# A change to a kernel

A Trainium2 kernel in Tile. Each change is traced through the code before it is run; then its result is given, and at the end why.

## The inputs

From the reference program:

~~~python
D_MODEL = 1024
BATCH = 1
SEQ = 256
DEPTH = 2
HEAD_DIM = 64
HEADS_A = 8
VDIM_A = 2 * HEAD_DIM
WIDTH_A = HEADS_A * VDIM_A
DILATED_GROUPS = ((128, 1), (512, 4), (2048, 16))
N_GROUPS_B = 3
HEADS_PER_GROUP_B = 4
HEADS_B = N_GROUPS_B * HEADS_PER_GROUP_B
WIDTH_B = HEADS_PER_GROUP_B * HEAD_DIM
D_FF = 4 * D_MODEL
ROPE_THETA = 500000.0
ROT_FRACTION = 4
Q_BLOCK = 128
EPS = 1e-6
NEG_INF = -1e30
Q_A_COLS = HEADS_A * 2 * HEAD_DIM
K_A_COLS = HEADS_A * 2 * HEAD_DIM
V_A_COLS = HEADS_A * VDIM_A
QKV_B_COLS = HEADS_B * HEAD_DIM
GATE_COLS = 2 * D_MODEL
IN_COLS = Q_A_COLS + K_A_COLS + V_A_COLS + 3 * QKV_B_COLS + GATE_COLS
IN_SPLITS = (
    Q_A_COLS,
    Q_A_COLS + K_A_COLS,
    Q_A_COLS + K_A_COLS + V_A_COLS,
    Q_A_COLS + K_A_COLS + V_A_COLS + QKV_B_COLS,
    Q_A_COLS + K_A_COLS + V_A_COLS + 2 * QKV_B_COLS,
    Q_A_COLS + K_A_COLS + V_A_COLS + 3 * QKV_B_COLS,
)
DEPTH_2 = 1
CTX_LEN = 256
GRID_W = 64
HY_WIDTH = 512
HY_BANDS = 16
def setup_inputs(seed=0):
    out = dict(first_inputs(seed))
    for name, value in second_inputs(seed + 1).items():
        if name != "x":
            out[name + "_2"] = value
    return out
def setup_inputs(seed=0):
    import zlib
    import numpy as np
    out = dict(_drawn_inputs(seed))
    spreads = {}
    factors = {'norm_mix_g': 6.361,
     'qk_gain_a': 8.0,
     'lambda_a': 5.119,
     'subln_g_a': 4.854,
     'qk_gain_b': 8.0,
     'gate_bias': 8.0,
     'norm2_post_2': 4.232,
     'hy_conv_b_2': 33.172,
     'hy_ffn_b1_2': 24.168,
     'hy_ffn_b2_2': 30.2,
     'hy_freq_2': 64.0,
     'rw_w_up_2': 2.823,
     'rw_ln_g_2': 50.43,
     'rw_ln_b_2': 200.0,
     'norm1_pre_2': 3.863,
     'norm1_post_2': 6.365,
     'hy_ffn_w1_2': 8.0,
     'hy_ffn_w2_2': 8.0,
     'hy_ffn_w3_2': 8.0,
     'rw_a0_2': 4.477,
     'rw_r_k_2': 2.817,
     'rw_k_k_2': 3.422}
    for name, (base, spread) in spreads.items():
        noise = np.random.default_rng([zlib.crc32(name.encode()), seed]).standard_normal(out[name].shape)
        drawn = base * np.exp(spread * noise) if base else spread * noise
        out[name] = jnp.asarray(drawn.astype(out[name].dtype))
    for name, factor in factors.items():
        out[name] = (out[name] * factor).astype(out[name].dtype)
    return out
~~~

## The kernel

This version passes the check below. Parts that the changes do not touch are left out, as marked.

~~~python
import math
from contextlib import ExitStack
import numpy as np
import concourse.bass as bass
import concourse.tile as tile
from concourse import mybir
from concourse.masks import make_identity
FT = mybir.dt.float32
FR = mybir.dt.float32r
I32 = mybir.dt.int32
AF = mybir.ActivationFunctionType
OP = mybir.AluOpType
AX = mybir.AxisListType
PSUM = bass.MemoryType.PSUM
D = 1024
S = 256
HA = 8
DH = 64
KT = D // 128
TWO_PI = 2.0 * math.pi
EPS = 1e-6
NPAIR = 13
PICKS = (0, 1, 4)
SLOTW = 1024
SPARE = 4
# ... lines 26 to 28 left out
    def __init__(self, v, tag):
        self.v, self.tag = v, tag
    def __getitem__(self, i):
        return self.v[i]
class Halves:
    def __init__(self, parts, per):
        self.parts, self.per = parts, per
    def __getitem__(self, i):
        p, k = i[0], i[1]
        if isinstance(k, slice):
            a, b = k.start, k.stop
            assert a // self.per == (b - 1) // self.per
            return self.parts[a // self.per][(p, slice(a % self.per, a % self.per + b - a)) + tuple(i[2:])]
        return self.parts[k // self.per][(p, k % self.per) + tuple(i[2:])]
class Stream:
    def __init__(self, g, chunks, rooms, ahead, whole):
        self.g, self.chunks, self.rooms, self.ahead = g, chunks, rooms, ahead
        self.retired = set()
        self.whole, self.used = whole, None
        self.raw = {}
        self.loaded = 0
        self.asides = [c for c, ch in enumerate(chunks) if not ch[3]]
        self.order = [(c, i) for c, ch in enumerate(chunks) if ch[3] for i in range(len(ch[3]))]
        self.split_pos = 0
        self.take_pos = 0
        self.parts = {}
    def pump_loads(self, most=-1):
        g = self.g
        while most and self.loaded < len(self.chunks) and self.rooms:
            key, ap, shape, _, _ = self.chunks[self.loaded]
            k, n = shape
            room = self.rooms.pop(0)
            t = (g.early if room == "wraw3" else g.wraw).tile([128, 2048], FT, name=room, tag=room)
            v = t[:, :k * n].rearrange("p (k n) -> p k n", k=k)
            g.nc.sync.dma_start(v, ap)
            self.raw[self.loaded] = v, room
            self.loaded += 1
            most -= 1
    def pump_splits(self):
        g = self.g
        nc = g.nc
        while self.split_pos < len(self.order) and self.split_pos < self.take_pos + self.ahead:
# ... lines 71 to 80 left out
            hl = g.wsp.tile([128, 2, 1024], FR, name="whl", tag="whl")
# ... lines 82 to 89 left out
    def free(self, c):
        room = self.raw.pop(c)[1]
        if room not in self.retired:
            self.rooms.append(room)
        self.pump_loads()
    def serve(self, upto):
        while self.asides and self.asides[0] < upto:
            c = self.asides.pop(0)
            self.chunks[c][4](self.raw[c][0])
            self.free(c)
# ... lines 100 to 114 left out
    def __init__(self, I, load):
        self.load = load
        self.aps = []
        for e in range(16):
            for n in ("exp_w1_2", "exp_w3_2"):
                w = I[n][0, e].rearrange("(k p) n -> k p n", p=128)
                self.aps += [w[k] for k in range(8)]
            w = I["exp_w2_2"][0, e].rearrange("(m p j) n -> m p (j n)", p=128, j=2)
            self.aps += [w[m] for m in range(8)]
        self.full, self.pos, self.back = [], 0, 0
    def more(self, rooms):
        for r in rooms:
            self.fill(r)
    def fill(self, room):
        if self.pos < len(self.aps):
            t = room[0]()
            self.load(t, self.aps[self.pos])
            self.full.append((t, room))
            self.pos += 1
        else:
            room[1]()
    def take(self):
        return self.full[0][0]
    def done(self):
        room = self.full.pop(0)[1]
        if self.back:
            self.back -= 1
            room[1]()
        else:
            self.fill(room)
def _linspace(a, b, n):
    f = np.float32
    step = (np.arange(n, dtype=f) / f(n - 1)).astype(f)
    o = (f(a) * (f(1) - step) + f(b) * step).astype(f)
    o[-1] = f(b)
    return o
# ... lines 151 to 185 left out
def vectors():
    v = [("c", "c", None, 8), ("c_2", "c_2", None, 8), ("c_ctx_2", "c_ctx_2", None, 8)]
    for l in range(2):
        v += [(f"ada_b{l}", "ada_b", l, 48), (f"g_mix{l}", "norm_mix_g", l, 8), (f"g_mlp{l}", "norm_mlp_g", l, 8),
              (f"gate_b{l}", "gate_bias", l, 16), (f"subln{l}", "subln_g_a", l, 1), (f"qka{l}", "qk_gain_a", l, 2),
              (f"qkb{l}", "qk_gain_b", l, 2)]
    for n, w in (("mod_b", 48), ("norm1_pre", 8), ("norm1_post", 8), ("norm2_pre", 8), ("norm2_post", 8), ("hy_conv_w", 36),
                 ("hy_conv_b", 12), ("hy_bias", 4), ("rw_mu", 28), ("rw_w0", 8), ("rw_a0", 8), ("rw_k_k", 4), ("rw_k_a", 4),
                 ("rw_r_k", 4), ("rw_ln_g", 4), ("rw_ln_b", 4), ("hy_ffn_b1", 1), ("hy_ffn_b2", 1), ("hy_freq", 1)):
        v.append((n, n + "_2", None, w))
    return v
def lay_out(inputs):
    arrays = dict(inputs)
    cols = []
    for _, n, part, w in vectors():
# ... lines 201 to 203 left out
        if a.shape[-1] == 64 and a.size == 64 * w:
            a = np.tile(a.reshape(w, 64), 2)
# ... lines 206 to 211 left out
def build(tc, I, out):
    nc = tc.nc
    with ExitStack() as es:
        g = Ctx()
        g.nc, g.tc = nc, tc
        g.cp = es.enter_context(tc.tile_pool(name="cp", bufs=1))
        g.wraw = es.enter_context(tc.tile_pool(name="wrawp", bufs=1))
        g.wsp = es.enter_context(tc.tile_pool(name="wspp", bufs=3))
        g.act = es.enter_context(tc.tile_pool(name="act", bufs=1))
        g.wk = es.enter_context(tc.tile_pool(name="wk", bufs=2))
        g.dram = es.enter_context(tc.tile_pool(name="dram", bufs=2, space=bass.MemoryType.DRAM))
        g.ps = es.enter_context(tc.tile_pool(name="ps", bufs=2, space=PSUM))
        early = es.enter_context(ExitStack())
        g.early = early.enter_context(tc.tile_pool(name="early", bufs=1))
        def late():
            early.close()
            return es.enter_context(tc.tile_pool(name="late", bufs=1))
        g.late = late
        _build(g, I, out)
def _build(g, I, out):
    nc, tc, cp, act, wk = g.nc, g.tc, g.cp, g.act, g.wk
    uid = [0]
    def pst(tag, dt=FT):
        uid[0] += 1
        return g.ps.tile([128, 512], dt, name=f"{tag}{uid[0]}", tag=tag, bufs={"mm": 3, "x": 4, "g": 1}[tag])
    def const(name, shape, dt=FT, pool=cp):
        return pool.tile(shape, dt, name=name, tag=name)
    class Pair:
        def __init__(self, tag, pool, width=2):
            self.tag, self.pool, self.width = tag, pool, width
            self.used, self.freed, self.tile, self.dt = set(), [0] * width, None, None
        def new(self, dt=FT):
            uid[0] += 1
            self.tile = self.pool.tile([128, self.width * SLOTW], dt, name=f"{self.tag}_{uid[0]}", tag=self.tag)
            self.dt = dt
            return self.tile
    pairs = [Pair(f"s{i}", act) for i in range(NPAIR)]
    clock = [0]
    def slot(name, shape, dt=FT, newest=False):
        n = int(np.prod(shape[1:]))
        assert n <= SLOTW, (name, shape)
        free = [(q.freed[h] if q.used else max(q.freed), i, h) for i, q in enumerate(pairs) for h in range(q.width)
                if h not in q.used and (not q.used or q.dt == dt)]
        halves = [f for f in free if pairs[f[1]].used]
        _, i, h = (max if newest else min)(halves if halves and sum(not q.used for q in pairs) <= SPARE else free)
        q = pairs[i]
        if not q.used:
            q.new(dt)
        q.used.add(h)
        v = q.tile[:shape[0], SLOTW * h:SLOTW * h + n]
        if len(shape) > 2:
            ax = "abcde"[:len(shape) - 1]
            v = v.rearrange(f"p ({' '.join(ax)}) -> p {' '.join(ax)}", **{a: d for a, d in zip(ax[1:], shape[2:])})
        return Slot(v, (q, h))
    def drop(*ts):
        for t in ts:
            q, h = t.tag
            q.used.remove(h)
            clock[0] += 1
            q.freed[h] = clock[0]
    SLOTS = {"t1": 5, "t2": 8, "small": 16}
    def wt(name, shape, dt=FT):
        uid[0] += 1
        n = int(np.prod(shape[1:]))
        tag = "small" if n <= 32 else "t1" if n <= 256 else "t2"
        assert n <= 516, (name, shape)
        return wk.tile(shape, dt, name=f"{name}_{uid[0]}", tag=tag, bufs=SLOTS[tag])
    def mm(*a, **k):
        nc.tensor.matmul(*a, **k)
    def mm3(o, wh, wl, xh, xl, start, stop, **kw):
        mm(o, wh, xh, start=start, stop=False, **kw)
        mm(o, wh, xl, start=False, stop=False, **kw)
        mm(o, wl, xh, start=False, stop=stop, **kw)
    def tall(w):
        return w.rearrange("(k p) n -> p k n", p=128)
    def by_tile(key, w, c0, c1):
        v = tall(w)
        return [(key, v[:, :, a:min(a + 256, c1)], (KT, min(a + 256, c1) - a),
                 [(0, KT, j, j + 128) for j in range(0, min(a + 256, c1) - a, 128)], None) for a in range(c0, c1, 256)]
    def by_rows(key, w, a, b):
        v = tall(w)
        step = 1024 // (b - a)
        return [(key, v[:, k0:k0 + 2 * step, a:b], (2 * step, b - a), [(k, k + step, 0, b - a) for k in (0, step)], None)
                for k0 in range(0, KT, 2 * step)]
    def by_fours(key, w):
        v = tall(w)
        return [(key, v[:, :, a:a + 512], (4, 512), [(0, 4, 0, 256), (0, 4, 256, 512)], None) for a in (0, 512)]
    mods = [const(f"mod{i}", [128, 48, 1 + i // 2]) for i in range(3)]
    def modulation(m, i):
# ... lines 301 to 303 left out
        def use(k):
            def f(w):
# ... lines 306 to 312 left out
                if k == 1:
                    st["a"] = g.early.tile([128, 512], FT, name=f"gacc{m}{i}", tag="gacc")
# ... lines 315 to 332 left out
    def among(main, asides):
        asides = [ch for a in asides for ch in modulation(*a)]
        out, n = [], 0
        for i, ch in enumerate(main):
            while n * len(main) < (i + 0.5) * len(asides):
                out.append(asides[n])
                n += 1
            out.append(ch)
        return out
# ... lines 342 to 355 left out
    def mlp_chunks(l):
        up = tall(I["w_mlp_up"][l])
        dn = I["w_mlp_down"][l].rearrange("(c k p) n -> c p k n", p=128, k=4)
        o = []
        for c in range(9):
            if c < 8:
                for a in range(512 * c, 512 * c + 512, 256):
                    o.append((("up", l), up[:, :, a:a + 256], (KT, 256), [(0, KT, 0, 128), (0, KT, 128, 256)], None))
            if c:
                for a in (0, 512):
                    o.append((("dn", l), dn[c - 1, :, :, a:a + 512], (4, 512), [(0, 4, 0, 256), (0, 4, 256, 512)], None))
        return o
# ... lines 368 to 383 left out
    ident = const("ident", [128, 128])
# ... lines 385 to 393 left out
    for name, _, _, w in vectors():
# ... lines 395 to 400 left out
        hs = [slot("mod0w", [128, 2, 512]) for _ in range(2)]
# ... lines 402 to 422 left out
    def cond(name, names):
        t = const(name, [128, KT, 32], pool=g.early)
        nc.vector.memset(t, 0.0)
        for i, n in enumerate(names):
            nc.scalar.activation(t[:, :, i:i + 1], col[n][:, :, None], AF.Silu)
        return t
    conds = [cond("cond1", ["c"]), cond("cond2", ["c_2", "c_ctx_2"])]
    def mod0_steps(n):
        for _ in range(n):
            hs = mod0w.pop(0)
            mod0.pop(0)[4]([hs[j // 2][:, j % 2] for j in range(4)])
            drop(*hs)
# ... lines 435 to 450 left out
    def whole_gains(l):
        for ab in "ab":
            for r in (0, 64):
                nc.vector.memset(col[f"qk{ab}{l}"][r:r + 16, :], 1.0)
# ... lines 455 to 466 left out
        nc.scalar.activation(cos_t, angr, AF.Sin, scale=0.5)
# ... lines 468 to 490 left out
        nc.vector.tensor_reduce(lams, lamp, axis=AX.X, op=OP.add)
# ... lines 492 to 502 left out
    def others():
# ... lines 504 to 520 left out
        yield
    def rsq(ss, scale, add):
        sh = list(ss.shape)
        u, y = wt("ru", sh), wt("ry", sh)
        nc.vector.tensor_scalar(u, ss, scale, add, op0=OP.mult, op1=OP.add)
        nc.gpsimd.tensor_tensor(y, u, nhalf[:sh[0]].to_broadcast(sh), op=OP.pow)
        return y
    class Sums:
        def __init__(self):
            self.p, self.n = pst("x"), 0
        def add2(self, x):
            sq = wt("sq", [128, 2, S])
            nc.scalar.activation(sq, x, AF.Square)
            for j in range(2):
                q = 32 * (self.n % 4)
                mm(self.p[q:q + 32, :S], ones[:, 0:32], sq[:, j], start=self.n < 4, stop=self.n >= 4)
                self.n += 1
        def rs(self, scale):
            part = wt("part", [128, S])
            nc.scalar.copy(part, self.p[:, :S])
            p = pst("x")
            for t in range(2):
                mm(p[:, t:t + 1], part[:, 128 * t:128 * t + 128], ones[:, 0:1], start=True, stop=True)
            return rsq(p[:, 0:2], scale / 32, EPS)
    def squares(x):
        ss = Sums()
        for k in range(0, KT, 2):
            ss.add2(x[:, k:k + 2])
        return ss
    def on_all(rs):
        p = pst("x")
        for t in range(2):
            dg = wt("dg", [128, 128])
            nc.vector.tensor_scalar(dg, ident, rs[:, t:t + 1], None, op0=OP.mult)
            mm(p[:, 128 * t:128 * t + 128], ones, dg, start=True, stop=True)
        return p[:, :S]
    def rms_bcast(x):
        return on_all(squares(x).rs(1.0 / D))
    def split(dst_h, dst_l, src):
        nc.scalar.copy(dst_h, src)
        nc.vector.tensor_sub(dst_l, src, dst_h.bitcast(FT))
    def halves(name, dt=FT):
        return Halves([slot(name, [128, 4, S], dt) for _ in range(2)], 4)
    def modulate(x, mul, add, exact=None, rs=None):
# ... lines 565 to 568 left out
        for k2 in range(0, KT, 2):
# ... lines 570 to 572 left out
            for k in range(2):
                m, a = mul[:, k2 + k:k2 + k + 1], add[:, k2 + k:k2 + k + 1]
                nc.scalar.activation(hH[:, k2 + k], xr[:, k], AF.Identity, scale=m, bias=a)
                if k < 0:
                    nc.scalar.activation(xn[:, k], xr[:, k], AF.Identity, scale=m, bias=a)
                else:
                    nc.vector.tensor_scalar(xn[:, k], xr[:, k], m, a, op0=OP.mult, op1=OP.add)
            nc.vector.tensor_sub(hL[:, k2:k2 + 2], xn, hH[:, k2:k2 + 2].bitcast(FT))
        return hH, hL
    def dropall(*hs):
        for h in hs:
            drop(*h.parts)
    def wst(key, xh, xl, nk, tiles, finish, per=1, outer=False, bank="mm"):
        for j0 in range(0, tiles, 2):
            p = pst(bank)
            nj = min(2, tiles - j0)
            if j0 == 0 and outer:
                w = [ws.piece(key) for _ in range(2 // per)]
                for k in range(nk):
                    for j in range(2):
                        cs = slice(128 * (j % per), 128 * (j % per) + 128)
                        wh, wl = (q[:, k, cs] for q in w[j // per])
                        mm3(p[:, 256 * j:256 * j + 256], wh, wl, xh[:, k], xl[:, k],
                            k == 0 and j == 0, k == nk - 1, skip_group_check=True)
                yield
                yield
            for j in range(0 if j0 or not outer else 2, nj):
                if j % per == 0:
                    wh, wl = ws.piece(key)
                for k in range(nk):
                    cs = slice(128 * (j % per), 128 * (j % per) + 128)
                    if wl is None:
                        mm(p[:, 256 * j:256 * j + 256], wh[:, k, cs], xh[:, k], start=k == 0, stop=k == nk - 1)
# ... lines 606 to 610 left out
    def alternate(gens):
        gens = list(gens)
        while gens:
            for g_ in list(gens):
                if next(g_, run) is run:
                    gens.remove(g_)
                else:
                    yield
    def staggered(gens, lag):
        live, i = [], 0
        gens = list(gens)
        while gens or live:
            if gens and i % lag == 0:
                live.insert(0, gens.pop(0))
            i += 1
            for g_ in list(live):
                if next(g_, run) is run:
                    live.remove(g_)
                else:
                    yield
    def urgent(gen, n):
        while True:
            with tc.high_priority(n):
                done = next(gen, run) is run
            if done:
                return
            yield
    def run(*gens):
        for _ in alternate(gens):
            pass
    def layer(l):
# ... lines 642 to 650 left out
        def projs(*todo):
            rest_ = iter(())
            for n, finish in todo:
                ps = [pst("mm") for _ in range(2)]
                for _ in proj(n, ps):
                    next(rest_, None)
                    yield
                for _ in rest_:
                    pass
                rest_ = alternate([finish(ps[t][:, :n], t, n) for t in range(2)])
            for _ in rest_:
                yield
        def proj(n, ps):
            step = 1024 // n
            for k0 in range(0, KT, step):
                wh, wl = ws.piece(("in", l))
                for t in range(2):
                    for k in range(step):
                        kk = k0 + k
                        o = ps[t][:, :n]
                        ts_ = slice(128 * t, 128 * t + 128)
                        mm(o, hH[:, kk, ts_], wh[:, k], start=kk == 0, stop=False)
                        mm(o, hH[:, kk, ts_], wl[:, k], start=False, stop=False)
                        mm(o, hL[:, kk, ts_], wh[:, k], start=False, stop=kk == KT - 1)
                    yield
        def qk_finish(ab, c, dst, pair0):
            gv = col[f"qk{ab}{l}"][:, c:c + 1]
            def f(p, t, n):
                t1, t2 = rope[l, ab, c]
                nh = n // 64
                qn = wt("qn", [128, 512])
                nc.scalar.copy(qn[:, :n], p)
                sq = wt("qsq", [128, 512])
                nc.scalar.activation(sq[:, :n], qn[:, :n], AF.Square)
                ss = wt("qss", [128, 8])
                nc.vector.tensor_reduce(ss[:, :nh], sq[:, :n].rearrange("p (h d) -> p h d", d=64), axis=AX.X, op=OP.add)
                ss = rsq(ss[:, :nh], 1.0 / DH, EPS)
                yield
                qv = qn[:, :n].rearrange("p (h d) -> p h d", d=64)
                nc.vector.tensor_tensor(qv, qv, ss[:, :nh, None].to_broadcast([128, nh, 64]), op=OP.mult)
                ra = wt("ropea", [128, 8, 16])
                rb = wt("ropeb", [128, 8, 16])
                nc.vector.tensor_tensor(ra[:, :nh], qv[:, :, 0:16], t1[:, t, None, :].to_broadcast([128, nh, 16]), op=OP.mult)
                for a, b in ((0, 8), (8, 0)):
                    nc.vector.tensor_tensor(rb[:, :nh, a:a + 8], qv[:, :, b:b + 8],
                                            t2[:, t, None, a:a + 8].to_broadcast([128, nh, 8]), op=OP.mult)
                nc.vector.tensor_add(qv[:, :, 0:16], ra[:, :nh], rb[:, :nh])
                yield
                with tc.high_priority(-30):
                    pt = pst("x")
                    for j in range(n // 128):
                        nc.tensor.transpose(pt[:, 128 * j:128 * j + 128], qn[:, 128 * j:128 * j + 128], ident)
                    nc.scalar.activation(dst[:, pair0:pair0 + n // 128, 128 * t:128 * t + 128],
                                         pt[:, :n].rearrange("p (j q) -> p j q", q=128), AF.Copy, scale=gv)
            return f
        def v_finish(dst):
            def f(p, t, n):
                nc.scalar.copy(dst[:, t, :n], p)
                yield
            return f
        qT = halves("qT")
        kT = halves("kT")
        vA = [slot("vA", [128, 2, 512]) for _ in range(2)]
        oaH = halves("oaH", FR)
        oaL = halves("oaL", FR)
        osc = wt("osc", [128, 1])
        nc.vector.tensor_scalar(osc, col[f"subln{l}"], 1.0 - (0.8 - 0.6 * math.exp(-0.3 * l)), None, op0=OP.mult)
        def attn_a(h, oh, ss, i0):
            pc = [pst("x") for _ in range(2)]
            for c in range(2):
                for t in range(2):
                    mm(pc[c][:, 256 * t:256 * t + 256], qT[64 * c:64 * c + 64, h, 128 * t:128 * t + 128],
                       kT[64 * c:64 * c + 64, h, :], start=True, stop=True)
            P, sm = [], []
            yield
            for c in range(2):
                m = wt("am", [128, 2])
                nc.vector.tensor_reduce(m, pc[c].rearrange("p (t k) -> p t k", t=2), axis=AX.X, op=OP.max)
                nc.vector.tensor_scalar(m, m, -0.125, None, op0=OP.mult)
                e = wt("aP", [128, 2, S])
                s = wt("as", [128, 2])
                for t in range(2):
                    nc.scalar.activation(e[:, t], pc[c][:, 256 * t:256 * t + 256], AF.Exp, bias=m[:, t:t + 1],
                                         scale=0.125, accum_out=s[:, t:t + 1])
                P.append(e)
                sm.append(s)
            r = wt("ar", [128, 2])
            nc.vector.reciprocal(r, sm[1])
            nc.vector.scalar_tensor_tensor(r, r, late["neglam"][:, l:l + 1], sm[0], op0=OP.mult, op1=OP.mult)
            nc.vector.reciprocal(i0, sm[0])
            w = P[1]
            for t in range(2):
                nc.vector.scalar_tensor_tensor(w[:, t], P[1][:, t], r[:, t:t + 1], P[0][:, t], op0=OP.mult, op1=OP.add)
            yield
            pw = pst("x")
            for kt in range(2):
                for t in range(2):
                    nc.tensor.transpose(pw[:, 256 * kt + 128 * t:256 * kt + 128 * t + 128],
                                        w[:, t, 128 * kt:128 * kt + 128], ident)
            wT = wt("awT", [128, 2, S])
            nc.scalar.copy(wT, pw.rearrange("p (k q) -> p k q", k=2))
            yield
            po = pst("x")
            for t in range(2):
                for kt in range(2):
                    mm(po[:, 128 * t:128 * t + 128], wT[:, kt, 128 * t:128 * t + 128],
                       vA[h // 4][:, kt, 128 * (h % 4):128 * (h % 4) + 128], start=kt == 0, stop=kt == 1)
            nc.vector.tensor_copy(oh, po[:, :S].rearrange("p (t v) -> p t v", t=2))
            for t in range(2):
                junk = wt("ao", [128, 128])
                nc.scalar.activation(junk, po[:, 128 * t:128 * t + 128], AF.Square, accum_out=ss[:, t:t + 1])
            yield
        def heads_a(half):
            o = slot("o", [128, 4, 2, 128])
            ss, i0 = wt("oss", [128, 4, 2]), wt("oi", [128, 4, 2])
            yield from staggered((attn_a(4 * half + j, o[:, j], ss[:, j], i0[:, j]) for j in range(4)), 2)
            nc.vector.tensor_mul(ss, ss, i0)
            nc.vector.tensor_mul(ss, ss, i0)
# ... lines 769 to 771 left out
            for j in range(0, 4, 2):
                o2 = o[:, j:j + 2].rearrange("p j t v -> p (j t) v")
                f2 = f[:, j:j + 2].rearrange("p j t -> p (j t)")
                nc.vector.tensor_tensor(o2, o2, f2[:, :, None].to_broadcast([128, 4, 128]), op=OP.mult)
                p = pst("x")
                for i in range(4):
                    nc.tensor.transpose(p[:, 128 * i:128 * i + 128], o2[:, i], ident)
                h = 4 * half + j
                pv = p.rearrange("p (j t) -> p j t", j=2)
                nc.scalar.activation(oaH[:, h:h + 2], pv, AF.Copy, scale=osc)
                nc.vector.scalar_tensor_tensor(oaL[:, h:h + 2], pv, osc, oaH[:, h:h + 2].bitcast(FT), op0=OP.mult,
                                               op1=OP.subtract)
                yield
            drop(o)
        def proj_a(half):
            yield from projs((512, qk_finish("a", 0, qT, 4 * half)), (512, qk_finish("a", 1, kT, 4 * half)),
                             (512, v_finish(vA[half])))
        def proj_b():
            q, k = ([(512, qk_finish("b", c, dst, 0)), (256, qk_finish("b", c, dst, 4))] for c, dst in ((0, qTb), (1, kTb)))
            yield from projs(*q, *k, (512, v_finish(vB[0])), (256, v_finish(vB[1])))
        if l:
            run(proj_a(0))
        else:
            run(proj_a(0), tables())
        run(proj_a(1), urgent(heads_a(0), 0), *(() if l else [others()]))
        tail = slot("bqk", [128, 2, 2, S])
        qTb = Halves([slot("qb", [128, 4, S]), tail[:, 0]], 4)
        kTb = Halves([slot("kb", [128, 4, S]), tail[:, 1]], 4)
        vB = [slot("vB", [128, 2, 512]), slot("vB2", [128, 2, S])]
        run(proj_b(), urgent(heads_a(1), 0))
        dropall(qT, kT)
        drop(*vA)
        ob = slot("ob", [128, 2, 2, S], FR)
        obH, obL = ob[:, 0], ob[:, 1]
        maskt = slot("maskc", [128, 4, S])
        nc.gpsimd.dma_start(maskt.v, I["c_mask"])
        def attn_b(hh):
            r0 = 64 * (hh % 2)
            pT = []
            for t in range(2):
                pa, pb = pst("x"), pst("x")
                sc = slot("bsc", [128, 3, S])
                for gi in range(3):
                    j = (4 * gi + hh) // 2
                    o = pa[:, 256 * gi - 256:256 * gi] if gi else pb[:, :256]
                    mm(o, qTb[r0:r0 + 64, j, 128 * t:128 * t + 128], kTb[r0:r0 + 64, j, :], start=True, stop=True)
                nc.vector.tensor_tensor(sc[:, 1:3], pa.rearrange("p (g k) -> p g k", g=2), maskt[:, 2:4], op=OP.add)
                nc.vector.tensor_tensor(sc[:, 0], pb[:, :256], maskt[:, t], op=OP.add)
                m = wt("bm", [128, 1])
                nc.vector.tensor_reduce(m, sc.v, axis=AX.XY, op=OP.max)
                nc.vector.tensor_scalar(m, m, -0.125, None, op0=OP.mult)
                s = wt("bs", [128, 1])
                nc.scalar.activation(sc.v, sc.v, AF.Exp, bias=m, scale=0.125, accum_out=s)
                nc.vector.reciprocal(s, s)
                nc.vector.tensor_scalar(sc.v, sc.v, s, None, op0=OP.mult)
                pT.append(sc)
                yield
            po = pst("x")
            for gi in range(3):
                pw = pst("x")
                for kt in range(2):
                    for t in range(2):
                        nc.tensor.transpose(pw[:, 256 * kt + 128 * t:256 * kt + 128 * t + 128],
                                            pT[t][:, gi, 128 * kt:128 * kt + 128], ident)
                PT = wt("bPT", [128, 2, S])
                nc.vector.tensor_copy(PT, pw.rearrange("p (k q) -> p k q", k=2))
                for kt in range(2):
                    vh = 4 * (gi % 2) + hh
                    mm(po[r0:r0 + 64, :S], vB[gi // 2][:, kt, 64 * vh:64 * vh + 64], PT[:, kt],
                       start=gi == 0 and kt == 0, stop=gi == 2 and kt == 1)
                yield
            drop(*pT)
            nc.scalar.copy(obH[r0:r0 + 64, hh // 2], po[r0:r0 + 64, :S])
            nc.vector.tensor_sub(obL[r0:r0 + 64, hh // 2], po[r0:r0 + 64, :S], obH[r0:r0 + 64, hh // 2].bitcast(FT))
        def heads_b():
            hs = [attn_b(hh) for hh in range(4)]
            for i in range(5):
                if i < 4:
                    for _ in range(2):
                        next(hs[i])
                        yield
                if i:
                    yield from hs[i - 1]
        gt = [halves("gate"), halves("gate")]
        hgb = wt("hgb", [128, 16])
        nc.vector.tensor_scalar(hgb, col[f"gate_b{l}"], 0.5, None, op0=OP.mult)
        def gate_finish(p, j0, nj):
            dst = gt[j0 // 8]
            for j in range(2):
                nc.scalar.activation(dst[:, (j0 + j) % 8], p[:, j], AF.Tanh, scale=0.5, bias=hgb[:, j0 + j:j0 + j + 1])
        run(wst(("gate", l), hH, hL, KT, 16, gate_finish), urgent(heads_b(), 0))
        drop(qTb.parts[0], kTb.parts[0], tail, *vB, maskt)
        dropall(hH, hL)
        yH, yL = halves("yH", FR), halves("yL", FR)
        ya = halves("ya")
        def a_finish(p, j0, nj):
            nc.vector.scalar_tensor_tensor(ya[:, j0:j0 + 2], gt[0][:, j0:j0 + 2], 1.0, p, op0=OP.add, op1=OP.mult)
        def b_finish(p, j0):
            t = wt("yb", [128, 2, S])
            nc.vector.scalar_tensor_tensor(t, gt[1][:, j0:j0 + 2], 1.0, p, op0=OP.add, op1=OP.mult)
            nc.vector.tensor_add(t, t, ya[:, j0:j0 + 2])
            split(yH[:, j0:j0 + 2], yL[:, j0:j0 + 2], t)
        run(wst(("ba", l), oaH, oaL, KT, 8, a_finish))
        for q in range(2):
            wh, wl = ws.piece(("bb", l))
            for pr in range(2):
                p = pst("mm")
                for j in range(2):
                    cs = slice(256 * pr + 128 * j, 256 * pr + 128 * j + 128)
                    for k in range(2):
                        mm3(p[:, 256 * j:256 * j + 256], wh[:, k, cs], wl[:, k, cs], obH[:, k], obL[:, k], k == 0, k == 1)
                b_finish(p.rearrange("p (j t) -> p j t", j=2), 4 * q + 2 * pr)
        dropall(*gt, ya, oaH, oaL)
        drop(ob)
        def res_finish(gate):
            def f(p, j0, nj):
                for j in range(2):
                    nc.vector.scalar_tensor_tensor(xT[:, j0 + j], p[:, j], gate[:, j0 + j:j0 + j + 1], xT[:, j0 + j],
                                                   op0=OP.mult, op1=OP.add)
            return f
        if l == 0:
            rest.append(second())
        hg = const(f"hg{l}", [128, KT])
        nc.vector.tensor_scalar(hg, mod[:, 16:24, 0], 0.5, None, op0=OP.mult)
# ... lines 896 to 899 left out
        ctx_proj, ctx_states, hyena_filter, _ = rest[0]
# ... lines 901 to 904 left out
        def up(c):
            uh, ul = us[c % 2]
            def f(p, j0, nj):
                r = wt("relu", [128, 2, S])
                nc.scalar.activation(r, p, AF.Relu)
                nc.vector.tensor_mul(r, r, r)
                split(uh[:, j0:j0 + 2], ul[:, j0:j0 + 2], r)
            yield from wst(("up", l), hH, hL, KT, 4, f, outer=c == 0)
        def mlp():
            yield from up(0)
            for c in range(8):
                if c + 1 < 8:
                    yield from up(c + 1)
                yield from wst(("dn", l), *us[c % 2], 4, 8, res_finish(mod[:, 40:48, 0]), per=2)
        if l:
            ws.retired.add("wraw3")
        for _ in mlp():
            next(bg, None)
        run(bg)
        drop(*us[0], *us[1])
        dropall(hH, hL)
    KAPPA = math.exp(-0.5)
    def to_rows(dst, src, n, width=4):
        for n0 in range(0, n, width):
            p = pst("x")
            for j in range(width):
                nc.tensor.transpose(p[:, 128 * j:128 * j + 128], src(n0 + j), ident)
            dst(n0, p[:, :128 * width])
    def second():
        def m2(i, v):
            return mods[2][:, 8 * i:8 * i + 8, v]
# ... lines 936 to 945 left out
        for par in range(2):
            r = slice(64 * par, 64 * par + 64)
            nc.vector.memset(blk[r, r], 1.0)
            nc.vector.tensor_copy(i64[r], ident[r, r])
            for ct in range(4):
                nc.vector.memset(hsel[r, ct, 2 * ct + par:2 * ct + par + 1], 1.0)
# ... lines 952 to 954 left out
        for ct in range(4):
            nc.tensor.transpose(p[:8, 128 * ct:128 * ct + 128], hsel[:, ct], ident)
        nc.vector.tensor_copy(hselT, p[:8].rearrange("p (a b) -> p a b", a=4))
        cmask = kept[:, 1]
# ... lines 959 to 978 left out
        def padded(p, nj):
            t = wt("pad", [128, 2, S + 2])
            nc.gpsimd.memset(t[:, :nj, 0:S + 2:S + 1], 0.0)
            nc.scalar.copy(t[:, :nj, 1:S + 1], p)
            return t
        def stencil(dst, t, j, wm, wp, wn, bias=None):
            nc.scalar.activation(dst, t[:, j, 1:S + 1], AF.Copy if bias is None else AF.Identity, scale=wm,
                                 **({} if bias is None else {"bias": bias}))
            nc.vector.scalar_tensor_tensor(dst, t[:, j, 0:S], wp, dst, op0=OP.mult, op1=OP.add)
            nc.vector.scalar_tensor_tensor(dst, t[:, j, 2:S + 2], wn, dst, op0=OP.mult, op1=OP.add)
        def mix_finish(dst, where):
            def f(p, j0, nj):
                t = padded(p, nj)
                for j in range(nj):
                    i = where[j0 + j]
                    stencil(dst[j0 + j], t, j, mus[:, i:i + 1], mu[:, i:i + 1], mu[:, 14 + i:15 + i])
            return f
        HALF = (slice(0, 64), slice(64, 128))
        def tiled(ap):
            return ap.rearrange("p a (c t) -> p a c t", t=64)
        def bcast_heads(small, use):
            p = pst("x")
            for t in range(2):
                nc.tensor.transpose(p[:8, 128 * t:128 * t + 128], small[:, 8 * t:8 * t + 8], ident)
            y = wt("hb", [8, S])
            nc.vector.tensor_copy(y, p[:8, :S])
            for ct in (0, 2):
                p = pst("x")
                for j in range(2):
                    mm(p[:, 256 * j:256 * j + 256], hselT[:, ct + j], y, start=True, stop=True)
                use(ct, p.rearrange("p (j t) -> p j t", j=2))
        def front(z, emit, R):
# ... lines 1011 to 1013 left out
            for ct in range(4):
# ... lines 1015 to 1017 left out
                for t in range(2):
                    mm(p[:, 8 * t:8 * t + 8], sq[:, 128 * t:128 * t + 128], hsel[:, ct], start=ct == 0 and t == 0,
                       stop=ct == 3, skip_group_check=True)
            ss = wt("kss", [128, 16])
            nc.vector.tensor_scalar(ss, p[:, :16], 1e-24, None, op0=OP.max)
            nc.gpsimd.tensor_tensor(ss, ss, nhalf.to_broadcast([128, 16]), op=OP.pow)
            yield
# ... lines 1025 to 1027 left out
            for t in range(2):
                vs = slot("vs", [128, 2, 2, 4, 64])
                for c in range(2):
                    R.vs.append(vs[:, c])
                    p = pst("x")
                    for ct in range(4):
# ... lines 1034 to 1036 left out
                    for par in range(2):
                        o = HALF[1 - par]
                        nc.scalar.copy(vs[o, c, par], p[o, :256].rearrange("p (a x) -> p a x", a=4))
                R.held.append(vs)
                yield
            if emit:
                R.km = slot("kms", [128, 4, S])
            else:
                drop(v)
            yield from staggered((front_tile(z, emit, R, nkk, d, t) for d in range(2) for t in range(2)), 1)
        def front_tile(z, emit, R, nkk, d, t):
            k, wa = z.k, z.wa
            ts_ = slice(128 * t, 128 * t + 128)
            sg, a = wt("sg", [128, 4, 128]), wt("ia", [128, 4, 128])
            for dst, r, b in ((sg, slice(0, 64), hw0), (a, slice(64, 128), ha0)):
                p = pst("x")
                for ct in range(4):
                    mm(p[:, 128 * ct:128 * ct + 128], wup[r, d, 128 * ct:128 * ct + 128], wa[r, ts_], start=True, stop=True)
                for ct in range(4):
                    nc.scalar.activation(dst[:, ct], p[:, 128 * ct:128 * ct + 128], AF.Tanh, scale=0.5,
                                         bias=b[:, 4 * d + ct:4 * d + ct + 1])
            nc.scalar.activation(sg, sg, AF.Identity, scale=0.5, bias=half)
            cs = wt("cs", [128, 4, 128])
            f1, f2 = sg.rearrange("p a t -> p (a t)"), cs.rearrange("p a t -> p (a t)")
            st = slice(None, None, -1) if d else slice(None)
            nc.vector.tensor_tensor_scan(f2[:, st], cmask, f1[:, st], 0.0, op0=OP.mult, op1=OP.add)
            e2 = sg
            nc.scalar.activation(e2, cs, AF.Exp, scale=-KAPPA)
            nc.scalar.activation(cs, cs, AF.Exp, scale=KAPPA)
            km = R.km[:, :, ts_] if emit and d == 0 else wt("km", [128, 4, 128])
            for ct in range(4):
                nc.scalar.activation(km[:, ct], a[:, ct], AF.Identity, scale=hka[:, ct:ct + 1], bias=hkb[:, ct:ct + 1])
            nc.vector.tensor_tensor(km, km, k[:, :, ts_], op=OP.mult)
            nc.vector.scalar_tensor_tensor(a, a, 1.0, nkk[:, :, ts_], op0=OP.add, op1=OP.mult)
# ... lines 1071 to 1073 left out
            if emit:
                R.ar[d, t] = slot("AR", [128, 2, 4, 128])
                AR = R.ar[d, t].v
            else:
                if t == 0:
                    R.ar[d, 0] = R.ar[d, 1] = slot("AR", [128, 2, 1, 4, 128])
                AR = R.ar[d, 0][:, t]
# ... lines 1081 to 1086 left out
            BK = slot("BK", [128, 4, 2, 2, 64])
# ... lines 1088 to 1104 left out
            T = R.T[d][:, 2 * t:2 * t + 2]
# ... lines 1106 to 1125 left out
        def prepare(emit, R, d, c):
            t, c2 = c // 2, c % 2
            BK, AR = R.bk[d, t], R.a[d, t]
# ... lines 1129 to 1168 left out
        def invert(emit, R):
            P, X = slot("P", [128, 32, 32]), slot("X", [128, 32, 32])
# ... lines 1171 to 1187 left out
            for t in range(2):
                for d in range(2):
                    e1, e2 = 32 * d, 32 * (1 - d)
                    T = R.T[d][:, 2 * t:2 * t + 2]
# ... lines 1192 to 1229 left out
            def bank(p):
                return p[:, :256].rearrange("p (a x) -> p a x", a=4)
# ... lines 1232 to 1271 left out
        def first(emit, R):
            for d in range(2):
                yield from prepare(emit, R, d, 3 * d)
# ... lines 1275 to 1301 left out
        def record():
            R = Ctx()
            R.ar, R.a, R.pr, R.bk, R.bkr, R.T, R.bks, R.held_, R.held, R.gone = {}, {}, {}, {}, {}, {}, {}, {}, [], []
            R.dl = g.dram.tile([128, 1024], FT, name=f"dl{uid[0]}", tag="dl")
            R.dx = g.dram.tile([128, 1024], FT, name=f"dx{uid[0]}", tag="dx")
            return R
# ... lines 1308 to 1312 left out
        C = Ctx()
        def ctx_proj():
            C.k, C.v, C.w = slot("ck", [128, 4, S]), slot("cv", [128, 4, S]), slot("cw", [128, S])
            run(wst("ctx", *chL, KT, 9, mix_finish([q[:, i] for q in (C.k, C.v) for i in range(4)] + [C.w.v], range(4, 13))))
            dropall(*chL)
        def ctx_states():
            R = record()
            C.wa = C.w.v
            yield from front(C, False, R)
            drop(C.w)
            yield from alternate([invert(False, R), first(False, R)])
            yield from back(False, R)
        H_ = Ctx()
        def hyena_filter():
# ... lines 1327 to 1366 left out
            H_.d = g.dram.tile([128, 5, 512], FT, name="hyd", tag="hyd", bufs=1)
# ... lines 1368 to 1371 left out
        def hyena_transforms():
            dft = H_.dft = [slot("dft", [128, 2, 2, S]), slot("dft1", [128, 1024])]
            nc.gpsimd.dma_start(dft[0].v, I["c_dft"][:, 0:2])
            H_.C, H_.S = dft[0][:, 0], dft[0][:, 1]
            H_.ST = dft[1][:, 0:512].rearrange("p (k n) -> p k n", k=2)
            nc.gpsimd.dma_start(H_.ST, I["c_dft"][:, 2])
        def hyena_operands():
            hyena_transforms()
            H_.P, H_.Q, H_.P0 = slot("P", [128, 2, 512]), slot("Q", [128, 2, 512]), H_.dft[1][:, 512:1024]
            nc.sync.dma_start(H_.P.v, H_.d[:, 0:2])
            nc.sync.dma_start(H_.Q.v, H_.d[:, 2:4])
            nc.sync.dma_start(H_.P0, H_.d[:, 4])
# ... lines 1384 to 1421 left out
        def tokens():
# ... lines 1423 to 1433 left out
            def hy_finish(p, j0, nj):
                t = padded(p, nj)
                for j in range(nj):
                    i = j0 + j
                    stencil(u3[i // 4][:, i % 4], t, j, cw[:, 12 + i:13 + i], cw[:, i:i + 1], cw[:, 24 + i:25 + i], cb[:, i:i + 1])
# ... lines 1439 to 1448 left out
            def gate_finish(dst):
                def f(p, j0, nj):
                    nc.scalar.activation(dst[:, j0:j0 + 2], p, AF.Tanh, scale=0.5)
                return f
            def hy_out(p, j0, nj):
                nc.vector.scalar_tensor_tensor(ya[:, j0:j0 + 2], ya[:, j0:j0 + 2], 1.0, p, op0=OP.add, op1=OP.mult)
            def gates():
                yield from wst("gate2", h, None, KT, 8, gate_finish(ya))
                yield from wst("hy_proj", H_.y, None, 4, 8, hy_out, per=2)
                drop(H_.y)
                yield from wst("gate2", h, None, KT, 8, gate_finish(gt), bank="g")
                dropall(h)
                yield
            R = record()
            def bonus():
                bon = R.km
                for ct in range(4):
                    nc.vector.scalar_tensor_tensor(bon[:, ct], bon[:, ct], col["rw_r_k"][:, ct:ct + 1], z.r[:, ct],
                                                   op0=OP.mult, op1=OP.mult)
                for ct in (0, 2):
                    p = pst("x")
                    for j in range(2):
                        mm(p[:, 256 * j:256 * j + 256], blk, bon[:, ct + j], start=True, stop=True)
                    nc.vector.tensor_tensor(bon[:, ct:ct + 2], z.v[:, ct:ct + 2], p.rearrange("p (j t) -> p j t", j=2), op=OP.mult)
                drop(z.r, z.v, wups)
# ... lines 1474 to 1497 left out
            def both(tag, ct, lhs, src):
                p = pst(tag)
                for j in range(2):
                    mm(p[:, 256 * j:256 * j + 256], lhs(ct + j), src(ct + j), start=True, stop=True)
                return p.rearrange("p (j t) -> p j t", j=2)
# ... lines 1503 to 1521 left out
            def norm(ct, p):
                y2 = y[:, ct:ct + 2]
                nc.vector.tensor_tensor(y2, y2, p, op=OP.mult)
                nc.vector.tensor_tensor(y2, y2, bon[:, ct:ct + 2], op=OP.add)
                split(ywH[:, ct:ct + 2], ywL[:, ct:ct + 2], y2)
# ... lines 1527 to 1529 left out
            def rw_out(p, j0, nj):
                t = wt("yb", [128, 2, S])
                nc.vector.scalar_tensor_tensor(t, gt[:, j0:j0 + 2], 1.0, p, op0=OP.add, op1=OP.mult)
                nc.gpsimd.tensor_add(t, t, ya[:, j0:j0 + 2])
                split(yH[:, j0:j0 + 2], yL[:, j0:j0 + 2], t)
# ... lines 1535 to 1540 left out
            def out_finish(p, j0, nj):
                ss.add2(p)
                for j in range(nj):
                    nc.vector.tensor_scalar(mx[:, j0 + j], p[:, j], pre[:, 3, j0 + j:j0 + j + 1], None, op0=OP.mult)
# ... lines 1545 to 1554 left out
    def slot_rooms(whole):
        def room(q):
            q.used = {0, 1}
            def back():
                clock[0] += 1
                q.used, q.freed = set(), [clock[0]] * 2
            return q.new, back
        return [room(q) for q in whole]
    def stream_rooms():
        def room(pool, tag):
            return lambda: pool.tile([128, 2048], FT, name=tag, tag=tag), lambda: None
        return [room(g.wraw, r) for r in ws.rooms] + [room(g.wsp, "whl")] * 3
# ... lines 1567 to 1609 left out
        nc.vector.tensor_reduce(m, aff, axis=AX.X, op=OP.max)
        nc.vector.tensor_tensor(aff, aff, m[:, :, None].to_broadcast([128, 2, 16]), op=OP.subtract)
        nc.scalar.activation(aff, aff, AF.Exp)
        nc.vector.tensor_reduce(m, aff, axis=AX.X, op=OP.add)
# ... lines 1614 to 1626 left out
        for _ in range(4):
# ... lines 1628 to 1660 left out
        def hidden():
            p = pst("mm")
            for k in range(KT):
                w = ex.take()
                for c in range(4):
                    mm(p[32 * c:32 * c + 32, :], x_[:, k, ee], w[:, 512 * c:512 * c + 512], start=k == 0, stop=k == KT - 1)
                ex.done()
            return p
# ... lines 1669 to 1722 left out
            def part(t, i):
                p = pst("x")
                mm(p, gT[64 * i:64 * i + 64, 128 * t:128 * t + 128], ty[64 * i:64 * i + 64], start=True, stop=True)
                return p
# ... lines 1727 to 1756 left out
def kernel(**inputs):
# ... lines 1758 to 1761 left out
    for name, a in list(lay_out(inputs).items()) + list(constants().items()):
        arrays["in_" + name] = a
        aps[name] = nc.dram_tensor("in_" + name, a.shape, mybir.dt.from_np(a.dtype), kind="ExternalInput").ap()
    out = nc.dram_tensor("out_0", (1, S, D), FT, kind="ExternalOutput").ap()
# ... lines 1766 to 1770 left out
~~~

## The check

Each version is built for the chip and then run in the instruction-level simulator with its race detector on. The run must end, and the outputs must be finite and agree with the reference within bounds. A version can fail by a data race, a semaphore race, a deadlock, NaN or inf, wrong values, a read of memory that it has not written, or a refusal by the build. The simulator fills memory that was never written with NaN and refuses most reads of bytes that still belong to an earlier tile. Tile gives a tile its slot at its first write; tiles of one tag take their slots in the order in which the code first writes them, while other ready work may be reordered; a deadlock over slots is found when the kernel is built.

## Change 1, to the kernel above

~~~diff
--- before.py
+++ after.py
@@ -717,8 +717,8 @@
         nc.vector.tensor_scalar(osc, col[f"subln{l}"], 1.0 - (0.8 - 0.6 * math.exp(-0.3 * l)), None, op0=OP.mult)
         def attn_a(h, oh, ss, i0):
             pc = [pst("x") for _ in range(2)]
-            for c in range(2):
-                for t in range(2):
+            for t in range(2):
+                for c in range(2):
                     mm(pc[c][:, 256 * t:256 * t + 256], qT[64 * c:64 * c + 64, h, 128 * t:128 * t + 128],
                        kT[64 * c:64 * c + 64, h, :], start=True, stop=True)
             P, sm = [], []
@@ -805,53 +805,55 @@
         obH, obL = ob[:, 0], ob[:, 1]
         maskt = slot("maskc", [128, 4, S])
         nc.gpsimd.dma_start(maskt.v, I["c_mask"])
-        def attn_b(hh):
-            r0 = 64 * (hh % 2)
-            pT = []
+        def attn_b(j2):
+            pT = [[None, None], [None, None]]
+            def scores(gi, t, o):
+                for h in range(2):
+                    j, r = 2 * gi + j2, slice(64 * h, 64 * h + 64)
+                    mm(o[h], qTb[r, j, 128 * t:128 * t + 128], kTb[r, j, :], start=True, stop=True)
+            pb = [pst("x") for _ in range(2)]
             for t in range(2):
-                pa, pb = pst("x"), pst("x")
-                sc = slot("bsc", [128, 3, S])
-                for gi in range(3):
-                    j = (4 * gi + hh) // 2
-                    o = pa[:, 256 * gi - 256:256 * gi] if gi else pb[:, :256]
-                    mm(o, qTb[r0:r0 + 64, j, 128 * t:128 * t + 128], kTb[r0:r0 + 64, j, :], start=True, stop=True)
-                nc.vector.tensor_tensor(sc[:, 1:3], pa.rearrange("p (g k) -> p g k", g=2), maskt[:, 2:4], op=OP.add)
-                nc.vector.tensor_tensor(sc[:, 0], pb[:, :256], maskt[:, t], op=OP.add)
-                m = wt("bm", [128, 1])
-                nc.vector.tensor_reduce(m, sc.v, axis=AX.XY, op=OP.max)
-                nc.vector.tensor_scalar(m, m, -0.125, None, op0=OP.mult)
-                s = wt("bs", [128, 1])
-                nc.scalar.activation(sc.v, sc.v, AF.Exp, bias=m, scale=0.125, accum_out=s)
-                nc.vector.reciprocal(s, s)
-                nc.vector.tensor_scalar(sc.v, sc.v, s, None, op0=OP.mult)
-                pT.append(sc)
-                yield
+                scores(0, t, [p[:, 256 * t:256 * t + 256] for p in pb])
+            for t in range(2):
+                pg = [pst("x") for _ in range(2)]
+                for gi in (1, 2):
+                    scores(gi, t, [p[:, 256 * gi - 256:256 * gi] for p in pg])
+                for h in range(2):
+                    sc = pT[h][t] = slot("bsc", [128, 3, S])
+                    nc.vector.tensor_tensor(sc[:, 1:3], pg[h].rearrange("p (g k) -> p g k", g=2), maskt[:, 2:4], op=OP.add)
+                    nc.vector.tensor_tensor(sc[:, 0], pb[h][:, 256 * t:256 * t + 256], maskt[:, t], op=OP.add)
+                    m = wt("bm", [128, 1])
+                    nc.vector.tensor_reduce(m, sc.v, axis=AX.XY, op=OP.max)
+                    nc.vector.tensor_scalar(m, m, -0.125, None, op0=OP.mult)
+                    s = wt("bs", [128, 1])
+                    nc.scalar.activation(sc.v, sc.v, AF.Exp, bias=m, scale=0.125, accum_out=s)
+                    nc.vector.reciprocal(s, s)
+                    nc.vector.tensor_scalar(sc.v, sc.v, s, None, op0=OP.mult)
+                    yield
             po = pst("x")
             for gi in range(3):
-                pw = pst("x")
+                PT = []
+                for h in range(2):
+                    pw = pst("x")
+                    for kt in range(2):
+                        for t in range(2):
+                            nc.tensor.transpose(pw[:, 256 * kt + 128 * t:256 * kt + 128 * t + 128],
+                                                pT[h][t][:, gi, 128 * kt:128 * kt + 128], ident)
+                    PT.append(wt("bPT", [128, 2, S]))
+                    (nc.scalar.copy if h else nc.vector.tensor_copy)(PT[h], pw.rearrange("p (k q) -> p k q", k=2))
+                yield
                 for kt in range(2):
-                    for t in range(2):
-                        nc.tensor.transpose(pw[:, 256 * kt + 128 * t:256 * kt + 128 * t + 128],
-                                            pT[t][:, gi, 128 * kt:128 * kt + 128], ident)
-                PT = wt("bPT", [128, 2, S])
-                nc.vector.tensor_copy(PT, pw.rearrange("p (k q) -> p k q", k=2))
-                for kt in range(2):
-                    vh = 4 * (gi % 2) + hh
-                    mm(po[r0:r0 + 64, :S], vB[gi // 2][:, kt, 64 * vh:64 * vh + 64], PT[:, kt],
-                       start=gi == 0 and kt == 0, stop=gi == 2 and kt == 1)
+                    for h in range(2):
+                        vh = 4 * (gi % 2) + 2 * j2 + h
+                        mm(po[64 * h:64 * h + 64, :S], vB[gi // 2][:, kt, 64 * vh:64 * vh + 64], PT[h][:, kt],
+                           start=gi == 0 and kt == 0, stop=gi == 2 and kt == 1)
                 yield
-            drop(*pT)
-            nc.scalar.copy(obH[r0:r0 + 64, hh // 2], po[r0:r0 + 64, :S])
-            nc.vector.tensor_sub(obL[r0:r0 + 64, hh // 2], po[r0:r0 + 64, :S], obH[r0:r0 + 64, hh // 2].bitcast(FT))
+            drop(*pT[0], *pT[1])
+            nc.scalar.copy(obH[:, j2], po[:, :S])
+            nc.vector.tensor_sub(obL[:, j2], po[:, :S], obH[:, j2].bitcast(FT))
         def heads_b():
-            hs = [attn_b(hh) for hh in range(4)]
-            for i in range(5):
-                if i < 4:
-                    for _ in range(2):
-                        next(hs[i])
-                        yield
-                if i:
-                    yield from hs[i - 1]
+            for j2 in range(2):
+                yield from attn_b(j2)
         gt = [halves("gate"), halves("gate")]
         hgb = wt("hgb", [128, 16])
         nc.vector.tensor_scalar(hgb, col[f"gate_b{l}"], 0.5, None, op0=OP.mult)
~~~

### Trace

1. The diff, hunk by hunk.
 - `attn_a`: the loops over `c` and `t` that write `pc[c]` swap nesting; two "x" banks, same operands.
 - `attn_b` takes `j2` (a head pair) instead of `hh`. `pT` becomes 2×2. A helper `scores` writes two banks, one per head.
 - `pb` is now two "x" tiles holding group 0 for both `t`; `pg` is two "x" tiles per `t` for groups 1 and 2; four `bsc` slots per call.
 - Transposes: two `pw` ("x") and two `bPT` ("t2") per group; the second copy goes to ScalarE; a yield is added.
 - `po` collects both heads, partitions 0-63 and 64-127; the final copy and subtract span 128 partitions.
 - `heads_b` runs two calls in sequence instead of four overlapped ones.

2. `attn_a`. The first writes were pc0 then pc1 and still are. The order is now pc0 t0, pc1 t0, pc0 t1, pc1 t1. Does a `start=True` at t1 damage the t0 half? By the Trainium skill's PSUM page, `first_mm` clears bits over the bank, not data, and each matmul here is a complete group (`start=True, stop=True`), so nothing later accumulates onto the half. Row tiles: `c` picks partitions 64c to 64c+63 and also the bank `pc[c]`, so two different row tiles never target one bank. Closed by `mm(pc[c][:, 256 * t:256 * t + 256], qT[64 * c:64 * c + 64, ...`.

3. Head indices. Old: `j = (4 * gi + hh) // 2`, rows 64*(hh%2). With hh = 2*j2 + h, j = 2*gi + j2 and rows 64h. First trip j2=0, gi=0: j=0. Middle j2=1, gi=1: j=3, old hh=2 gives (4+2)//2 = 3. Last j2=1, gi=2: j=5, old hh=3 gives 11//2 = 5. `qTb` holds indices 0-3 in the first part and 4-5 in `tail`; an integer index passes through `Halves`. Indices agree.

4. Values. `vh = 4 * (gi % 2) + 2 * j2 + h` equals the old 4*(gi%2)+hh. The last trip has gi=2, vh=3, columns 192-255 of `vB[1]`, whose width is S=256. For gi=1, vh reaches 7, columns 448-511 of 512. In range.

5. Score layout and masks. Group 0, tile t lands in `pb[h]` columns 256t to 256t+255, read back as `pb[h][:, 256 * t:256 * t + 256]`. Groups 1 and 2 land in columns 0-255 and 256-511 of `pg[h]`, read as a (g k) view into `sc[:, 1:3]`. The masks are `maskt[:, 2:4]` and `maskt[:, t]`, as before. All three thirds of `sc` are written before `tensor_reduce(m, sc.v...)`. Each add has one PSUM input and one SBUF input, which meets the VectorE limit of one PSUM tensor input.

6. Row tiles in the scores. h=0 uses array rows 0-63 and `o[0]`, h=1 rows 64-127 and `o[1]`. The two matmuls may run concurrently; can they meet in one bank? `o` is built from `for p in pb` or `for p in pg`, two separate tiles padded to a bank each. All writes to `pb[0]` come from h=0. A slot reused later by another tile passes first through VectorE readers and the release. Closed.

7. PSUM slots, "x" with 4 bufs. First writes: pb0, pb1, pg0, pg1 (four live). Then t=1: pg0', pg1'. These need the first pg tiles released; their last readers are the `sc[:, 1:3]` adds of t=0, coded before, and those adds need only `pg`, the mask and a slot. `pb` stays live until the t=1 adds. Next pw0, pw1 of gi=0: pb or pg' must be free, all readers coded earlier. `po` is obtained before the loop, but its first write comes after pw0, pw1; then po, pw0, pw1 are three live. At gi=1 the next two pw may take the fourth slot and one freed by a `PT` copy that needs no later tile. For j2=1, pb0, pb1 follow the last pw. Is another "x" user in the way? The partner is `wst(("gate", l), ...)`, bank "mm", with `gate_finish` writing only by Tanh. Part of `wst` is left out, but its printed bank is "mm". `proj_b`'s `pt` tiles are coded before this run begins. No cycle is found.

8. Accumulation in `po`. Order for gi=0, kt=0: h=0 start, h=1 start, then kt=1 h=0, h=1, and so on to stop at gi=2, kt=1. Two groups are open in one bank. Does the second start wipe the first? M=64 at partition 0 covers quadrants 0 and 1; at partition 64 it covers quadrants 2 and 3. The zero region is bank × written quadrants, and the PSUM page states groups in different quadrants of one bank are independent. K is 128 for both, so they are column tiles, which may share a bank. A group check on interleaving: `hidden` interleaves four 32-partition groups in one bank without `skip_group_check`, so partition-disjoint groups are accepted there. Here the ranges are disjoint too.

9. SBUF slots. Old peak of `bsc`: two from `hs[i]` and two from `hs[i-1]`, four. New: four per call, dropped before the next call starts, since `yield from attn_b(j2)` exhausts the generator and `drop(*pT[0], *pT[1])` precedes its end. Four each way, size 768 ≤ 1024. Each element is a `Slot` with `.tag`, so `drop` works. The transposes reading `pT[h][t]` are issued before the drop, and a later writer of the same half meets tracked accesses of the pair's tile.

10. Work tiles. "small": two per (h, t), 8 per call, 16 in all, as before; `hgb` and `osc` hold slots for long, but `bm` and `bs` are short. "t2" has 8 slots; two `PT` are live, perhaps four with overlap. `PT` is rebound per gi; the matmuls after the yield read the current pair, both written just before by VectorE (h=0) and ScalarE (h=1). Either engine may read PSUM and write fp32 to SBUF.

11. Output. `po` rows 0-63 hold head 2*j2, 64-127 head 2*j2+1, matching the old `obH[r0:r0 + 64, hh // 2]`. `obH[:, j2]` is [128, 256], as is `po[:, :S]`; all 128 partitions are written. The copy precedes the subtract that reads it; ScalarE and VectorE both read the `po` bank, and the same-bank pair is serialized by Tile's dependencies. Both `j2` fill `ob` before `mm3(... obH[:, k], obL[:, k] ...)`, because `run` exhausts both generators.

12. Scheduling of weights. `ws.piece` is called only by the gate `wst`, so stream order is unchanged. Yields from `heads_b`: 4 + 6 per call, 20 in all; the old form also gave 20. Any leftover is drained by `alternate`.

13. Weighing. No fault was found in indices, slots, banks or operands. The riskiest new access is the pair of interleaved accumulation groups in `po`; `po[64 * h:64 * h + 64, :S]` closes it, since the halves occupy different quadrants. A remaining doubt is the four-slot "x" budget under left-out lines. The forecast is that the version passes.

Verdict before the run: it passes the check (chance of passing: 90 in 100).

### Result

The version passed the check. It also gave the right result on a Trainium2 chip.

## Why change 1 passed

A near version failed with a data race:

~~~text
PsumBankConflict: PSUM bank conflict (core 0): PE WRITE(x352_2053) and the earlier PE WRITE(x352_2053) both use PSUM bank 2, partitions 0-31, and nothing orders them: the earlier instruction is PE instruction #900 and engine PE is only synchronized with PE instructions through #863. PSUM collision: two Tensor Engine matmuls from different row tiles (stationary operands at SBUF partitions 0 and 64, tiling mode 64x128) write the same PSUM bank quadrant (partitions 0-127 and 0-127) without ordering. The PE array runs different row tiles of one tiling mode concurrently; on trn2 this is NRT error 1004 (PSUM_COLLISION) at 4 or more fp32 columns per matmul and silently wrong sums at 1-2 columns.
[cut]
~~~

From that version to this one:

~~~diff
--- before.py
+++ after.py
@@ -808,15 +808,19 @@
         def attn_b(j2):
             pT = [[None, None], [None, None]]
+            def scores(gi, t, o):
+                for h in range(2):
+                    j, r = 2 * gi + j2, slice(64 * h, 64 * h + 64)
+                    mm(o[h], qTb[r, j, 128 * t:128 * t + 128], kTb[r, j, :], start=True, stop=True)
+            pb = [pst("x") for _ in range(2)]
             for t in range(2):
-                pg, pb = [pst("x") for _ in range(2)], pst("x")
-                for gi in (1, 2, 0):
-                    for h in range(2):
-                        j, r = 2 * gi + j2, slice(64 * h, 64 * h + 64)
-                        o = pg[h][:, 256 * gi - 256:256 * gi] if gi else pb[:, 256 * h:256 * h + 256]
-                        mm(o, qTb[r, j, 128 * t:128 * t + 128], kTb[r, j, :], start=True, stop=True)
+                scores(0, t, [p[:, 256 * t:256 * t + 256] for p in pb])
+            for t in range(2):
+                pg = [pst("x") for _ in range(2)]
+                for gi in (1, 2):
+                    scores(gi, t, [p[:, 256 * gi - 256:256 * gi] for p in pg])
                 for h in range(2):
                     sc = pT[h][t] = slot("bsc", [128, 3, S])
                     nc.vector.tensor_tensor(sc[:, 1:3], pg[h].rearrange("p (g k) -> p g k", g=2), maskt[:, 2:4], op=OP.add)
-                    nc.vector.tensor_tensor(sc[:, 0], pb[:, 256 * h:256 * h + 256], maskt[:, t], op=OP.add)
+                    nc.vector.tensor_tensor(sc[:, 0], pb[h][:, 256 * t:256 * t + 256], maskt[:, t], op=OP.add)
                     m = wt("bm", [128, 1])
                     nc.vector.tensor_reduce(m, sc.v, axis=AX.XY, op=OP.max)
~~~

The change could most easily have broken in the score matmuls. Pairing two heads puts row tiles at partitions 0-63 and 64-127 back to back, since `r = slice(64 * h, 64 * h + 64)`, and the PE array runs such tiles concurrently. The deciding rule, given by the message and by the Trainium skill's PSUM page, is that two row tiles of one tiling mode may not write one bank quadrant unordered.

Here `mm(o[h], ...)` gets `o` from `for p in pb` or `for p in pg`, so each head writes its own "x" tile, and each tile is padded to a bank. Group 0 of both `t` shares a bank, but only within one head: `p[:, 256 * t:256 * t + 256]`.

The near version had a single `pb` per `t`, with `pb[:, 256 * h:256 * h + 256]`: h=0 and h=1 wrote two halves of one bank. Its message names one tile, x352_2053, written twice by PE, from "SBUF partitions 0 and 64", mode 64x128. Disjoint columns did not help, because the conflict is by bank and quadrant. That the pair is the gi=0 matmuls is likely; the message names the tile, not the source line.

The outputs in `po` also share a bank, but contract over all 128 partitions and lie in different quadrants.

The trace in hindsight. Step 6 decided it: it asked whether the h=0 and h=1 row tiles meet in one bank and closed that with `for p in pb`; step 2 did the same for `attn_a`. Step 8 separated the column tiles of `po` by quadrant.

Step 13 ranks "the pair of interleaved accumulation groups in `po`" as the riskiest access; the near version shows it was the score banks of step 6.

Step 7's "No cycle is found" rested on the partly left-out `wst`; the pass settles the four-slot "x" doubt. Counts recomputed: 4 + 6 yields per call and two calls make 20; the old form had 2 + 3 yields per head and four heads, also 20. Step 12 is right.

To carry over. When a change makes matmuls of one tiling mode with stationary operands at partitions 0 and 64 adjacent, check that the two row tiles write different PSUM banks or different quadrants, or that a wait or an explicit drain orders them; disjoint columns of one bank quadrant are not enough.
